# A change to a kernel

A Trainium2 kernel in raw Bass for eight cores. Each change is traced through the code before it is run; then its result is given, and at the end why.

## The inputs

From the reference program:

~~~python
D_MODEL = 1024
BATCH = 8
SEQ = 2048
DEPTH = 2
D_CONV = 512
CONV_WIDTH = 3
N_HEADS = 8
QK_NOPE = 64
QK_ROPE = 32
V_HEAD = 64
Q_LORA = 384
KV_LORA = 256
ROPE_THETA = 10000.0
Q_BLOCK = 128
D_FF = 2816
N_EXPERTS = 8
TOP_K = 2
D_FF_EXPERT = 1408
N_DENSE = (DEPTH + 1) // 2
N_MOE = DEPTH // 2
EPS = 1e-6
IN_WIDTHS = (D_CONV, D_CONV, D_CONV, Q_LORA, KV_LORA, QK_ROPE, D_MODEL, D_MODEL)
D_IN = sum(IN_WIDTHS)
def setup_inputs(seed: int = 0) -> dict:
    key = jax.random.key(seed)
    ks = jax.random.split(key, 24)
    f32 = jnp.float32
    def nrm(k, shape, fan_in):
        return jax.random.normal(k, shape, f32) * (fan_in ** -0.5)
    def gain(k, shape):
        return 1.0 + 0.02 * jax.random.normal(k, shape, f32)
    x = jax.random.normal(ks[0], (BATCH, SEQ, D_MODEL), f32)
    offset = jax.random.randint(ks[1], (BATCH, 1), 0, 1024, dtype=jnp.int32)
    positions = offset + jnp.arange(SEQ, dtype=jnp.int32)[None, :]
    return {
        "x": x,
        "positions": positions,
        "attn_norm": gain(ks[2], (DEPTH, D_MODEL)),
        "w_in": nrm(ks[3], (DEPTH, D_MODEL, D_IN), D_MODEL),
        "conv_w": nrm(ks[4], (DEPTH, CONV_WIDTH, D_CONV), CONV_WIDTH),
        "w_conv_out": nrm(ks[5], (DEPTH, D_CONV, D_MODEL), D_CONV),
        "q_norm": gain(ks[6], (DEPTH, Q_LORA)),
        "w_uq": nrm(ks[7], (DEPTH, Q_LORA, N_HEADS * (QK_NOPE + QK_ROPE)), Q_LORA),
        "kv_norm": gain(ks[8], (DEPTH, KV_LORA)),
        "w_ukv": nrm(ks[9], (DEPTH, KV_LORA, N_HEADS * (QK_NOPE + V_HEAD)), KV_LORA),
        "w_mla_out": nrm(ks[10], (DEPTH, N_HEADS * V_HEAD, D_MODEL), N_HEADS * V_HEAD),
        "w_o": nrm(ks[11], (DEPTH, D_MODEL, D_MODEL), D_MODEL),
        "ffn_norm": gain(ks[12], (DEPTH, D_MODEL)),
        "w_gate": nrm(ks[13], (N_DENSE, D_MODEL, D_FF), D_MODEL),
        "w_up": nrm(ks[14], (N_DENSE, D_MODEL, D_FF), D_MODEL),
        "w_down": nrm(ks[15], (N_DENSE, D_FF, D_MODEL), D_FF),
        "router": nrm(ks[16], (N_MOE, D_MODEL, N_EXPERTS), D_MODEL),
        "w_gate_e": nrm(ks[17], (N_MOE, N_EXPERTS, D_MODEL, D_FF_EXPERT), D_MODEL),
        "w_up_e": nrm(ks[18], (N_MOE, N_EXPERTS, D_MODEL, D_FF_EXPERT), D_MODEL),
        "w_down_e": nrm(ks[19], (N_MOE, N_EXPERTS, D_FF_EXPERT, D_MODEL), D_FF_EXPERT),
        "final_norm": gain(ks[20], (D_MODEL,)),
    }
~~~

## The kernel

This version passes the check below. Parts that the changes do not touch are left out, as marked.

~~~python
import contextlib
import math
import numpy as np
import concourse.bass as bass
import concourse.mybir as mybir
from concourse.bass_utils import run_bass_kernel_spmd
F32 = mybir.dt.float32
BF16 = mybir.dt.bfloat16
I32 = mybir.dt.int32
ALU = mybir.AluOpType
AF = mybir.ActivationFunctionType
AX = mybir.AxisListType
D = 1024
S = 2048
KC = 8
TT = 512
NT = 4
NH = 8
DIN = 4256
DFF = 2816
DFE = 1408
NE = 8
EPS = 1e-6
NV = 80
SCALE = 1.0 / math.sqrt(96.0)
ARENA_BYTES = 145440
GSZ = (6, 5)
LAYERS = (0, 1)
T4 = range(NT)
NF = 11
CAP = 2048
UNIT = 256
BIGS = 8
SMALLS = 7
NPOS = 2 * BIGS + SMALLS
XG_ROWS = NE * CAP + 2 * UNIT
C_REV, C_EOFF, C_THR, C_IOTA8, C_E, C_LT, C_OFF4, C_PART, C_IOTA64, C_X, C_X256, C_END = (
    128, 136, 144, 152, 160, 168, 232, 236, 237, 301, 316, 331)
BLOCKS = []
for _i in range(BIGS):
    BLOCKS.append((len(BLOCKS), 2 * _i, 4))
    if _i < SMALLS:
        BLOCKS.append((len(BLOCKS), 2 * BIGS + _i, 2))
NB = len(BLOCKS)
SLOT = [b // 2 % 2 for b in range(NB)]
SLOT_USERS = [[b for b in range(NB) if SLOT[b] == z] for z in range(2)]
GU_OF = (0, 0, 1, 1, 1, 1, 2, 2, 2, 2, 2)
GU_PART = [[f for f in range(NF) if GU_OF[f] == q] for q in range(3)]
CASTS = [("gu", e, f, 1) for e in range(NE) for f in range(NF)] + [
    ("d", e, f, 3 if f == 8 else 2) for e in range(NE) for f in (0, 2, 4, 6, 8)]
FILL = XG_ROWS // 512
AWAY = 65536
class Signal:
    def __init__(self, sem, events, step=1):
        self.sem = sem
        self.at = {}
        for e in events:
            self.at[e] = (len(self.at) + 1) * step
    def __getitem__(self, event):
        return self.at[event]
def tsl(t):
    return slice(t * TT, (t + 1) * TT)
def kview(w2d):
    return w2d.rearrange("(c p) n -> p c n", p=128)
# ... lines 65 to 78 left out
STATS = stat_groups()
STAT_INFO = {g: (n, feat) for g, n, feat in STATS}
def woven(g, n, pieces):
    out = [("sq", g, 0), ("sq", g, 1)]
    for i in range(n):
        out += pieces[i:i + 1]
        out.append(("sum", g, i))
        if i + 2 < n:
            out.append(("sq", g, i + 2))
    return out + pieces[n:]
def normed(g):
    return [("norm", g, k) for k in range(KC)]
def latent_steps(t):
    kv, q, nxt = ("kv", t), ("q", t), ("A", t + 1)
    out = [("lat", t, 3), ("lat", t, 4), ("sq", kv, 0), ("sq", kv, 1), ("lat", t, 0), ("sum", kv, 0), ("lat", t, 1),
           ("sum", kv, 1), ("rstd", kv), ("ckvn", t), ("lat", t, 2), ("sq", q, 0), ("sq", q, 1), ("kr", t, 0), ("sum", q, 0),
           ("sq", q, 2), ("sum", q, 1), ("k", t, 0), ("sum", q, 2), ("rstd", q), ("cqn", t)]
    out += [("k", t, i) for i in range(1, 4)]
    for g in range(2):
        out += [("qp", t, 2 * g), ("qp", t, 2 * g + 1), ("rope", t, g)]
    pieces = [("v", t, i) for i in range(4)] + [("qn", t, i) for i in range(4)]
    if t + 1 == NT:
        return out + pieces
    return out + woven(nxt, 8, pieces) + [("rstd", nxt)] + normed(nxt)
COST = {"lat": 8, "kr": 8, "k": 2, "v": 2, "qn": 3, "qp": 3, "sum": 1}
DENSE = [(s[0], *s[1:]) for t in T4 for s in latent_steps(t) if s[0] in ("lat", "kr", "k", "v", "qn", "qp")]
DENSE_NO = {k: n for n, k in enumerate(DENSE)}
Q_SLOTS = 12
ITEMS = [(t, h, kc) for t in T4 for h in range(NH) for kc in range(4 * t + 4)]
def mixer_steps():
# ... lines 109 to 112 left out
    total = {t: sum(COST.get(s[0], 0) for s in f) for t, f in fills.items()}
    for i in range(len(ITEMS) + 2):
        if i < len(ITEMS):
            yield ("score", i)
        if i >= 2:
# ... lines 118 to 120 left out
            place = (h * nk + kc + 1) / (NH * nk)
            fill = fills[t + 1]
            while fill and done[t + 1] <= total[t + 1] * place / 0.85:
                step = fill.pop(0)
                done[t + 1] += COST.get(step[0], 0)
                yield step
# ... lines 127 to 133 left out
MIXER = list(mixer_steps())
# ... lines 135 to 151 left out
def ffn_chunks():
    g = 0
    for e in range(2):
        c0 = 0
        for size in GSZ:
            for cc in range(size):
                yield g, size, cc, c0 + cc, e
            c0 += size
            g += 1
def down_order(g):
    if g < 3:
        return [(j, t) for j in range(KC) for t in T4]
    return [(j, t) for t in T4 for j in range(KC)]
def n_items(qt):
    return NH * (4 * qt + 4)
def build_nc():
    nc = bass.Bass("TRN2", target_bir_lowering=False)
    def din(name, shape, dt=F32):
        return nc.dram_tensor(name, list(shape), dt, kind="ExternalInput").ap()
# ... lines 171 to 189 left out
    out_d = nc.dram_tensor("out", [S, D], F32, kind="ExternalOutput").ap()
    WGUB = [nc.dram_tensor(f"WGUB{q}", [NE * 128, len(fs) * 2 * D], BF16).ap() for q, fs in enumerate(GU_PART)]
    WDB = nc.dram_tensor("WDB", [NE * 128, NF * D], BF16).ap()
    XG = nc.dram_tensor("XG", [XG_ROWS, D], BF16).ap()
    YD = nc.dram_tensor("YD", [NPOS * UNIT, D], F32).ap()
    XD = nc.dram_tensor("XD", [S, D], F32).ap()
    XND = nc.dram_tensor("XND", [2, NT, 128, KC * TT], BF16).ap()
    TABD = nc.dram_tensor("TABD", [2, 16, S], F32).ap()
    with contextlib.ExitStack() as es:
        XRES = es.enter_context(nc.sbuf_tensor("XRES", [128, KC, S], F32))
        VECS = es.enter_context(nc.sbuf_tensor("VECS", [128, NV], F32))
        CB = es.enter_context(nc.sbuf_tensor("CB", [128, 384], BF16))
        ONESB = es.enter_context(nc.sbuf_tensor("ONESB", [128, 128], BF16))
        ZB = es.enter_context(nc.sbuf_tensor("ZB", [128, 256], BF16))
        ARENA = es.enter_context(nc.sbuf_tensor("ARENA", [128, ARENA_BYTES // 2], BF16))
        PS = [es.enter_context(nc.psum_tensor(f"PS{i}", [128, 512], F32)) for i in range(8)]
        def signal(name, events, step=1):
            return Signal(es.enter_context(nc.semaphore(name)), list(events), step)
        IDENTB = CB[:, 0:128]
        TRIB = CB[:, 128:256]
        EARLIER = CB[:, 256:384]
        def view(off, shape, dt):
            n = int(np.prod(shape))
            esz = 4 if dt in (F32, I32) else 2
            assert off % 4 == 0 and off + n * esz <= ARENA_BYTES, (off, shape, ARENA_BYTES)
            a = ARENA[:, off // 2: off // 2 + n * esz // 2]
            if dt != BF16:
                a = a.bitcast(dt)
            if len(shape) == 2:
                a = a.rearrange("p (a b) -> p a b", a=shape[0])
            elif len(shape) == 3:
                a = a.rearrange("p (a b c) -> p a b c", a=shape[0], b=shape[1])
            return a
        class Alloc:
            def __init__(self, start=0):
                self.off = start
            def get(self, shape, dt):
                n = int(np.prod(shape))
                esz = 4 if dt in (F32, I32) else 2
                v = view(self.off, shape, dt)
                self.off += (n * esz + 63) // 64 * 64
                return v
        al = Alloc()
        HN = al.get([KC, S], BF16)
        ATT = view(0, [4, S], BF16)
        QT = view(16384, [Q_SLOTS, TT], BF16)
        PT = [view(28672 + n * 1024, [TT], BF16) for n in range(4)]
        CONVIN = view(16384, [4, S], BF16)
        KT = al.get([NH, S], BF16)
        V = al.get([16, 4, 192], BF16)
        al.off += 32
        w1_off = al.off
        WIN = al.get([KC, 640], BF16)
        WKR = al.get([KC, 64], BF16)
        WKV = al.get([2, 1024], BF16)
        WQ = al.get([3, 1024], BF16)
        CQN = al.get([3, TT], BF16)
        XN = [al.get([KC, TT], BF16)]
        SQ = [al.get([TT], BF16) for _ in range(2)]
        RS = al.get([TT], F32)
        cf_off = al.off
        CF32 = al.get([4, TT], F32)
        CKVN = al.get([2, TT], BF16)
        COS = al.get([TT], F32)
        SIN = al.get([TT], F32)
        RDEN = al.get([TT], F32)
        RS_A = al.get([TT], F32)
        assert al.off <= ARENA_BYTES, al.off
        LAT_SLOT = (2, 3, 0, 0, 1)
        Q_T1, Q_T2 = (CF32[:, 2, :], CF32[:, 0, :]), (CF32[:, 3, :], CF32[:, 1, :])
        K_T1, K_T2 = (KT[96:128, n, 0:1024].bitcast(F32) for n in range(2))
        RT0, RT2, RT3 = (view(cf_off + n * 1024, [S // 8], F32) for n in range(3))
        RT1 = view(cf_off + 3072, [S // 8], I32)
        XN.append(view(cf_off + 8192, [KC, TT], BF16))
        WC = [view(o, [KC, 512], BF16) for o in (w1_off, w1_off + 8192, cf_off)]
        C_T2, CSB, C_T1 = (view(w1_off + 16384 + n * 2048, [TT], F32) for n in range(3))
        CU = view(81920, [4, TT + 2], F32)
        assert 81920 + 4 * (TT + 2) * 4 <= w1_off
        al = Alloc(32768)
        WGA = al.get([KC, 1024], BF16)
        WGB = al.get([KC, 1024], BF16)
        WCO = al.get([4, D], BF16)
        WMO = al.get([4, D], BF16)
        assert al.off <= 81920
        WO = view(w1_off, [KC, D], BF16)
        MERGED = view(cf_off, [KC, TT], BF16)
        G_SG = [CSB, C_T1]
        al = Alloc(32768)
        HB = [al.get([GSZ[n], S], BF16) for n in range(2)]
        F_SG = [al.get([TT], F32) for _ in range(2)]
        assert al.off <= 81920
        WGU = [(view(o, [KC, 128], BF16), view(o + 2048, [KC, 128], BF16)) for o in (81920, 86016, cf_off)]
        WDS = [view(cf_off + 4096 + n * 2048, [D], BF16) for n in range(6)]
        al = Alloc()
        CF = al.get([C_END], F32)
        IDENTF = CF[:, 0:128]
        ROUT = al.get([KC, NE], F32)
        GR = al.get([KC, NE], F32)
        LG = al.get([6, 4 * NE], F32)
        SM = al.get([4, 4], F32)
        DM = al.get([16], F32)
        MASK = al.get([16 * NE], BF16)
        BASE = al.get([17, NE], F32)
        SLF = al.get([2, 16], F32)
        SLI = al.get([2, 16], I32)
        T64 = [al.get([8, 8], F32) for _ in range(3)]
        POS = al.get([8, 8], F32)
        PO = al.get([2, NE], F32)
        TV = al.get([27, NE], F32)
        ROWS = al.get([2, 16], F32)
        AWAYF = al.get([16], F32)
        XIDX = al.get([NB, 4], I32)
        WIDX = al.get([NB], I32)
        YIDX = al.get([2, 16], I32)
        EU = al.get([3, 32], F32)
        EUI = al.get([32], I32)
        COMB = al.get([4, 16], F32)
        SS = al.get([3, 16], F32)
        F1_SQ = [al.get([TT], BF16) for _ in range(2)]
        F1_RS = al.get([TT], F32)
        XB = al.get([KC, TT], BF16)
        HMID = al.get([NF, TT], BF16)
        M_SG = [al.get([TT], F32) for _ in range(2)]
        YS = [al.get([D], F32) for _ in range(2)]
        XS = [al.get([D], BF16) for _ in range(4)]
        gu_off = al.off
        GUR = [al.get([NF * 2 * D], BF16) for _ in range(2)]
        assert al.off <= ARENA_BYTES, al.off
        DR = [XRES[:].rearrange("p c s -> p (c s)")[:, z * NF * 512:(z + 1) * NF * 512].bitcast(BF16) for z in range(2)]
        LOOK = HMID.rearrange("p a b -> p (a b)")[:, 0:4096].bitcast(F32).rearrange("p (a b) -> p a b", a=32)
        TX = [HMID.rearrange("p a b -> p (a b)")[:, 4096 + 2 * NB * NE * i:4096 + 2 * NB * NE * (i + 1)].bitcast(F32).rearrange(
            "p (a b) -> p a b", a=NB) for i in range(6)]
        al = Alloc(gu_off + 14 * 4096)
        HNT = [al.get([KC, TT], BF16) for _ in range(2)]
        HT = [al.get([D], BF16) for _ in range(8)]
        assert al.off <= ARENA_BYTES, al.off
        al = Alloc(gu_off)
        YG = [al.get([2, D], F32) for _ in range(6)]
        XO = [al.get([D], F32) for _ in range(8)]
        GF = al.get([D], F32)
        assert al.off <= ARENA_BYTES, al.off
        JUNK = XB.rearrange("p a b -> p (a b)")[:, 0:D]
        SQ_OF = {"R": F1_SQ}
        RS_OF = {"kv": RS, "q": RS, "R": F1_RS}
        LT = [(l, t) for l in LAYERS for t in T4]
        LT = [(l, t) for l in LAYERS for t in T4]
# ... lines 336 to 349 left out
        wq_in = signal("wq_in", LAYERS, 16)
        v_ones = signal("v_ones", LAYERS)
        xn = signal("xn", [(g, k) for g, n, _ in STATS if g[1] == "A" for k in range(KC)])
        xnd_out = signal("xnd_out", LT, 16)
# ... lines 354 to 361 left out
        q_rope = signal("q_rope", [(l, t, g) for l, t in LT for g in range(2)])
        items = [(l, i) for l in LAYERS for i in range(len(ITEMS))]
        heads = [(l, t, h) for l in LAYERS for t in T4 for h in range(NH)]
        score = signal("score", items)
# ... lines 366 to 373 left out
        WGA_IN, WCO_IN, WMO_IN, WO_IN, WGB_IN = wmix_in
# ... lines 375 to 388 left out
        EV_NO = {k: n for n, k in enumerate(evs)}
        dns = [(g, j, t) for g in range(4) for j, t in down_order(g)]
        DN_NO = {k: n for n, k in enumerate(dns)}
# ... lines 392 to 395 left out
        silu = signal("silu", evs)
        hid = signal("hid", evs)
        down_ps = signal("down_ps", dns)
        ffn_res = signal("ffn_res", dns)
        cast = [signal(f"cast{i}", range(i, len(CASTS), 2), 16) for i in range(2)]
        z_set = signal("z_set", [0])
        z_done = [signal(f"z_done{i}", range(i, FILL, 2), 16) for i in range(2)]
        rout_in = signal("rout_in", range(2), 16)
        rout_g = signal("rout_g", [0])
# ... lines 405 to 423 left out
        BCP_NO = {k: n for n, k in enumerate(bcp)}
# ... lines 425 to 427 left out
        BF_NO = {k: n for n, k in enumerate(bf)}
# ... lines 429 to 432 left out
        YT_NO = {k: n for n, k in enumerate(yt)}
# ... lines 434 to 436 left out
        Y_NO = {k: n for n, k in enumerate(y_tiles)}
# ... lines 438 to 448 left out
        def vcol(i):
            return VECS[:, i:i + 1]
        def barrier(eng, works=True):
            if works:
                eng.drain().then_inc(stage_end.sem, 1)
            eng.wait_ge(stage_end.sem, 3)
        XT_V = xT.rearrange("(c p) s -> p c s", p=128)
        SQ_NO = {k: n for n, k in enumerate(squared.at)}
        SQ_KEYS = list(squared.at)
        GROUPS = [g for g, _, _ in STATS]
        def stat_src(g, i):
            if g[1] in ("kv", "q"):
                return CF32[:, LAT_SLOT[i + 3 if g[1] == "kv" else i], :]
            return XRES[:, i, tsl(g[2])]
# ... lines 463 to 499 left out
        def pe_sum(pe, g, i):
            n = STAT_INFO[g][0]
            at = GROUPS.index(g)
            if i == 0 and at > 0:
                pe.wait_ge(logged.sem, logged[GROUPS[at - 1]])
            pe.wait_ge(squared.sem, squared[g, i])
            pe.matmul(PS[7][:], lhsT=ONESB[:], rhs=SQ_OF.get(g[1], SQ)[SQ_NO[g, i] % 2], start=i == 0, stop=i == n - 1,
                      skip_group_check=True).then_inc(summed.sem, 1)
        def act_stats(act, g):
            for i in range(STAT_INFO[g][0]):
                act_square(act, g, i)
            act_rstd(act, g)
        def pe_stats(pe, g):
            for i in range(STAT_INFO[g][0]):
                pe_sum(pe, g, i)
        def xn_of(st, t):
            return XN[0] if st == "A" else XN[t % 2]
        def pe_acc(pe, out, pairs, ready=None):
            n = len(pairs)
            for i, (lhsT, rhs) in enumerate(pairs):
                if ready is not None:
                    ready(i)
                last = pe.matmul(out, lhsT=lhsT, rhs=rhs, start=i == 0, stop=i == n - 1, skip_group_check=True)
            return last
        def dense_bank(l, key):
            return PS[5 + (l * len(DENSE) + DENSE_NO[key]) % 2]
        def pe_mixer(pe, l):
            def dense(key, out, pairs, ready=None):
                no = DENSE_NO[key]
                if no >= 2:
                    pe.wait_ge(dense_out.sem, dense_out[l, DENSE[no - 2]])
                elif l > 0:
                    pe.wait_ge(dense_out.sem, dense_out[l - 1, DENSE[no - 2]])
                pe_acc(pe, out, pairs, ready).then_inc(dense_ps.sem, 1)
# ... lines 534 to 538 left out
            for step in MIXER:
# ... lines 540 to 585 left out
                elif what == "pv":
# ... lines 587 to 589 left out
                    if kc == 0:
                        if h == 0 and t == 0:
                            pe.wait_ge(v_ones.sem, v_ones[l])
                        if (t, h) >= (0, 2):
                            pe.wait_ge(att.sem, att[(l, t, h - 2) if h >= 2 else (l, t - 1, h + 6)])
# ... lines 595 to 597 left out
        def pe_conv(pe, l):
            for t in T4:
                xnt = xn_of("C", t)
                pe.wait_ge(xnd_in[t % 2].sem, xnd_in[t % 2][l, "C", t])
                for c in range(4):
                    for i in range(3):
                        if i == 0:
# ... lines 605 to 607 left out
                            elif c == 0:
                                pe.wait_ge(prob.sem, prob[l, len(ITEMS) - 1])
                            else:
                                pe.wait_ge(att.sem, att[l, NT - 1, NH - 1])
# ... lines 612 to 616 left out
        def pe_gates(pe, l):
            WO_BANKS = (0, 3, 1, 4)
# ... lines 619 to 661 left out
        def pe_ffn(pe):
            slots = []
            last = (0, "F", NT - 1)
            for n, (g, size, cc, f, e) in enumerate(ffn_chunks()):
# ... lines 666 to 670 left out
                for t in T4:
                    no = EV_NO[n, t]
                    pg = (no % 2) * 2
                    if no >= 2:
                        pe.wait_ge(hid.sem, hid[evs[no - 2]])
                    for i in range(2):
                        if no < 2:
# ... lines 678 to 684 left out
                if cc == size - 1:
                    for s in slots:
                        pe.wait_ge(wd_in[s % 6].sem, wd_in[s % 6][s])
                    for j, t in down_order(g):
                        no = DN_NO[g, j, t]
                        if j == 0:
                            pe.wait_ge(hid.sem, hid[n, t])
                        if no >= 2:
                            pe.wait_ge(ffn_res.sem, ffn_res[dns[no - 2]])
# ... lines 694 to 697 left out
        def pe_residual(pe, i):
            for x in range(2):
                if i > 0:
                    pe.wait_ge(xt_sb.sem, xt_sb[i - 1, x])
                for k in range(4):
                    mm = pe.transpose(PS[2 + x][:, k * 128:(k + 1) * 128], XRES[:, 4 * x + k, i * 128:(i + 1) * 128], IDENTF)
                mm.then_inc(xt_ps.sem, 1)
        def pe_rank(pe, t):
            if t > 0:
                pe.wait_ge(rank.sem, rank[t - 1, 4])
            pe.wait_ge(route.sem, route[t, 14])
            mask = MASK[:, t * 4 * NE:(t + 1) * 4 * NE]
            pe.matmul(PS[6][:, 0:32], lhsT=EARLIER, rhs=mask, start=True, stop=True, skip_group_check=True)
            pe.matmul(PS[6][:, 32:64], lhsT=ONESB[:], rhs=mask, start=True, stop=True, skip_group_check=True
                      ).then_inc(rank_ps.sem, 1)
# ... lines 713 to 794 left out
        def act_tables(act):
            for i, tab in enumerate((RT2, RT3)):
                act.wait_ge(rope_arg.sem, rope_arg[7 + 6 * i])
                act.activation(out=tab, in_=tab, func=AF.Sin).then_inc(rope_sin.sem, 1)
# ... lines 799 to 825 left out
        def act_conv(act, l):
            act.wait_ge(cu_zero.sem, cu_zero[l])
            for t in T4:
                for c in range(4):
                    act.wait_ge(conv_ps.sem, conv_ps[l, t, c, 0])
                    if (t, c) > (0, 0):
                        act.wait_ge(conv_v.sem, conv_v[(l, t, c - 1, 0) if c else (l, t - 1, 3, 0)])
                    act.copy(out=CSB, in_=PS[3 * (c % 2)][:]).then_inc(conv_c.sem, 1)
# ... lines 834 to 849 left out
        def act_ffn(act):
            last = (0, "F", NT - 1)
            for n in chunks:
                for t in T4:
# ... lines 854 to 860 left out
                    if no >= 2:
                        act.wait_ge(hid.sem, hid[evs[no - 2]])
                    act.activation(out=F_SG[no % 2], in_=PS[(no % 2) * 2][:], func=AF.Silu).then_inc(silu.sem, 1)
            act_stats(act, (1, "A", 0))
        def act_route(act):
            def residual(i):
                if i >= 2:
                    act.wait_ge(xd_out[i % 2].sem, xd_out[i % 2][i - 2])
                for x in range(2):
                    act.wait_ge(xt_ps.sem, xt_ps[i, x])
                    act.copy(out=YS[i % 2][:, x * TT:(x + 1) * TT], in_=PS[2 + x][:]).then_inc(xt_sb.sem, 1)
# ... lines 872 to 885 left out
            def gather(b):
                w = 128 * BLOCKS[b][2]
                for c in range(4):
                    act.wait_ge(xb_ps.sem, xb_ps[b, c])
                    if b > 0 and c == 0:
                        act.wait_ge(m_ps.sem, m_ps[b - 1, NF - 1, 1])
                    bank = PS[6 + BCP_NO[b, c] % 2][:].bitcast(BF16).rearrange("p (x s) -> p x s", x=2)
                    act.copy(out=XB[:, 2 * c:2 * c + 2, 0:w], in_=bank[:, :, 0:w]).then_inc(xb_sb.sem, 1)
# ... lines 894 to 905 left out
        def act_output(act):
            for i in tiles16:
                act.wait_ge(mix_y.sem, mix_y[i, 1])
                act.activation(out=JUNK, in_=XO[i % 8], func=AF.Square, accum_out=SS[:, 0, i:i + 1]).then_inc(ss_sum.sem, 1)
                act.wait_ge(ss_sum.sem, ss_sum[i])
                act.activation(out=SS[:, 1, i:i + 1], in_=SS[:, 0, i:i + 1], func=AF.Ln, bias=EPS, scale=1.0 / D
                               ).then_inc(ss_log.sem, 1)
                act.wait_ge(ss_log.sem, ss_log[i])
                act.activation(out=SS[:, 2, i:i + 1], in_=SS[:, 1, i:i + 1], func=AF.Exp, scale=-0.5).then_inc(ss_rs.sem, 1)
        def dve_tables(dve):
            dve.wait_ge(const_in.sem, const_in[1])
            dve.tensor_copy(out=RT0, in_=RT1).then_inc(rope_arg.sem, 1)
            dve.wait_ge(rope_arg.sem, rope_arg[0])
            dve.tensor_scalar(out=RT0, in0=RT0, scalar1=vcol(74), scalar2=None, op0=ALU.mult).then_inc(rope_arg.sem, 1)
            for i, (tab, shift) in enumerate(((RT2, 0.0), (RT3, math.pi / 2))):
                dve.wait_ge(rope_arg.sem, rope_arg[1 + 6 * i])
                dve.tensor_scalar(out=tab, in0=RT0, scalar1=shift, scalar2=1.0 / (2 * math.pi), op0=ALU.add, op1=ALU.mult
                                  ).then_inc(rope_arg.sem, 1)
                dve.wait_ge(rope_arg.sem, rope_arg[2 + 6 * i])
                dve.tensor_copy(out=RT1, in_=tab).then_inc(rope_arg.sem, 1)
                dve.wait_ge(rope_arg.sem, rope_arg[3 + 6 * i])
                dve.tensor_copy(out=tab, in_=RT1).then_inc(rope_arg.sem, 1)
                dve.wait_ge(rope_arg.sem, rope_arg[4 + 6 * i])
                dve.scalar_tensor_tensor(out=tab, in0=tab, scalar=-2 * math.pi, in1=RT0, op0=ALU.mult, op1=ALU.add
                                         ).then_inc(rope_arg.sem, 1)
                dve.wait_ge(rope_arg.sem, rope_arg[5 + 6 * i])
                dve.tensor_scalar(out=tab, in0=tab, scalar1=shift, scalar2=3.1415925, op0=ALU.add, op1=ALU.min
                                  ).then_inc(rope_arg.sem, 1)
                dve.wait_ge(rope_arg.sem, rope_arg[6 + 6 * i])
                dve.tensor_scalar(out=tab, in0=tab, scalar1=-3.1415925, scalar2=None, op0=ALU.max).then_inc(rope_arg.sem, 1)
        def dve_norm(dve, g, k):
            l, st, t = g
# ... lines 938 to 954 left out
        def dve_mixer(dve, l):
# ... lines 956 to 958 left out
            for step in MIXER:
# ... lines 960 to 962 left out
                elif what in ("lat", "kr", "k", "v", "qn"):
# ... lines 964 to 972 left out
                    elif what == "kr":
# ... lines 974 to 978 left out
                        dve.wait_ge(dense_out.sem, dense_out[l, step])
                        dve.tensor_tensor(out=KT[64:96, 0, tsl(t)], in0=K_T1, in1=K_T2, op=ALU.add).then_inc(k_rot.sem, 1)
                    elif what == "k":
                        dve.tensor_copy(out=KT[0:64, 2 * i, tsl(t)], in_=bank[0:64, :])
                        dve.tensor_copy(out=KT[0:64, 2 * i + 1, tsl(t)], in_=bank[64:128, :]).then_inc(dense_out.sem, 1)
                    elif what == "v":
                        dve.tensor_copy(out=V[:, 4 * t + i, :, :].rearrange("p a (x e) -> p a x e", e=64)[:, :, 0:3:2, :],
                                        in_=bank[:].rearrange("p (a x e) -> p a x e", a=4, x=2)).then_inc(dense_out.sem, 1)
                    else:
# ... lines 988 to 991 left out
                        dve.tensor_copy(out=QT[0:64, at % Q_SLOTS, :], in_=bank[0:64, :])
                        dve.tensor_copy(out=QT[0:64, at % Q_SLOTS + 1, :], in_=bank[64:128, :]).then_inc(dense_out.sem, 1)
                elif what == "ckvn":
                    t = step[1]
# ... lines 996 to 1063 left out
        def dve_gates(dve, l):
            WO_BANKS = (0, 3, 1, 4)
# ... lines 1066 to 1087 left out
            def v3(i):
                return LG[:, i, :].rearrange("p (b e) -> p b e", e=NE)
            def bc(ap2):
                return ap2.unsqueeze(2).to_broadcast([128, 4, NE])
# ... lines 1092 to 1119 left out
            def v3(i):
                return LG[:, i, :].rearrange("p (b e) -> p b e", e=NE)
# ... lines 1122 to 1144 left out
        TABLE_IDX = 66
        def dve_table(dve):
            at = [0]
            def follows():
                if at[0] > 0:
                    dve.wait_ge(table.sem, table[at[0] - 1])
                at[0] += 1
            def tt(out, in0, in1, op):
                follows()
                dve.tensor_tensor(out=out, in0=in0, in1=in1, op=op).then_inc(table.sem, 1)
            def ts(out, in0, s1, s2, op0, op1):
                follows()
                dve.tensor_scalar(out=out, in0=in0, scalar1=s1, scalar2=s2, op0=op0, op1=op1).then_inc(table.sem, 1)
            def stt(out, in0, scalar, in1, op0, op1):
                follows()
                dve.scalar_tensor_tensor(out=out, in0=in0, scalar=scalar, in1=in1, op0=op0, op1=op1).then_inc(table.sem, 1)
            def total(out, in_):
                follows()
                dve.reduce_sum(out=out, in_=in_, axis=AX.X).then_inc(table.sem, 1)
            def by_e(row):
                return row.unsqueeze(2).to_broadcast([128, 8, 8])
            def by_u(row):
                return row.unsqueeze(1).to_broadcast([128, 8, 8])
            def const(c, n):
                return CF[:, c:c + n]
# ... lines 1170 to 1225 left out
            def by_b(row):
                return row.unsqueeze(1).to_broadcast([128, NB, NE])
            def of_b(col):
                return col.unsqueeze(2).to_broadcast([128, NB, NE])
# ... lines 1230 to 1247 left out
            tt(T64[0][:, 0, 0:SMALLS], pairs[:, :, 0], pairs[:, :, 1], ALU.is_equal)
            tt(away_small, away_small, T64[0][:, 0, 0:SMALLS], ALU.max)
            ts(away, away, float(AWAY), None, ALU.mult, ALU.bypass)
            stt(away, expert, 128.0, away, ALU.mult, ALU.add)
            ts(WIDX, away, const(C_PART, 1), None, ALU.add, ALU.bypass)
            tt(XIDX, start.unsqueeze(2).to_broadcast([128, NB, 4]),
               const(C_OFF4, 4).unsqueeze(1).to_broadcast([128, NB, 4]), ALU.add)
            assert at[0] == TABLE_IDX
            tt(ta, by_u(const(C_IOTA8, 8)), by_e(two_p), ALU.is_lt)
            tt(tb, by_u(const(C_IOTA8, 8)), by_e(lo), ALU.add)
            tt(tb, tb, by_e(single), ALU.subtract)
            tt(tb, tb, ta, ALU.mult)
            tt(POS, tb, by_e(single), ALU.add)
            assert at[0] == len(table.at), at
        def dve_lookup(dve):
            sl = SLF.rearrange("p a b -> p (a b)")
# ... lines 1264 to 1268 left out
            dve.scalar_tensor_tensor(out=EU[:, 1, :], in0=EU[:, 0, :], scalar=-float(UNIT), in1=sl, op0=ALU.mult, op1=ALU.add
                                     ).then_inc(look.sem, 1)
            dve.tensor_tensor(out=LOOK, in0=CF[:, C_IOTA64:C_IOTA64 + 64].unsqueeze(1).to_broadcast([128, 32, 64]),
                              in1=EU[:, 0, :].unsqueeze(2).to_broadcast([128, 32, 64]), op=ALU.is_equal
                              ).then_inc(look.sem, 1)
            dve.wait_ge(table.sem, table[len(table.at) - 1])
            dve.wait_ge(look.sem, look[3])
            dve.tensor_tensor(out=LOOK, in0=LOOK, in1=POS.rearrange("p a b -> p (a b)").unsqueeze(1).to_broadcast(
                [128, 32, 64]), op=ALU.mult).then_inc(look.sem, 1)
            dve.wait_ge(look.sem, look[4])
# ... lines 1279 to 1282 left out
        def dve_weights(dve):
            dve.wait_ge(comb.sem, comb[0])
            dve.tensor_scalar(out=COMB[:, 1, :], in0=COMB[:, 0, :], scalar1=1.0, scalar2=None, op0=ALU.add
                              ).then_inc(comb.sem, 1)
            dve.wait_ge(comb.sem, comb[1])
            dve.reciprocal(out=COMB[:, 2, :], in_=COMB[:, 1, :]).then_inc(comb.sem, 1)
            dve.wait_ge(comb.sem, comb[2])
            dve.tensor_tensor(out=COMB[:, 3, :], in0=COMB[:, 0, :], in1=COMB[:, 2, :], op=ALU.mult).then_inc(comb.sem, 1)
        def dve_ffn(dve):
            for n, (g, size, cc, f, e) in enumerate(ffn_chunks()):
                for t in T4:
# ... lines 1294 to 1298 left out
                    dve.tensor_tensor(out=HB[g % 2][:, cc, tsl(t)], in0=F_SG[no % 2], in1=PS[(no % 2) * 2 + 1][:],
                                      op=ALU.mult).then_inc(hid.sem, 1)
                    if n == 0 and t == 1:
                        for k in range(KC):
# ... lines 1303 to 1311 left out
        def dve_moe(dve):
            dve.memset(BASE[:, 0, :], 0.0).then_inc(base_0.sem, 1)
            dve.wait_ge(rout_in.sem, rout_in[1])
            dve.tensor_tensor(out=GR, in0=ROUT, in1=VECS[:, 24:32].unsqueeze(2).to_broadcast([128, KC, NE]),
                              op=ALU.mult).then_inc(rout_g.sem, 1)
            for t in T4:
# ... lines 1318 to 1349 left out
            def final(i):
                dve.wait_ge(ss_rs.sem, ss_rs[i])
                dve.scalar_tensor_tensor(out=XO[i % 8], in0=XO[i % 8], scalar=SS[:, 2, i:i + 1], in1=GF, op0=ALU.mult,
                                         op1=ALU.mult).then_inc(fin.sem, 1)
# ... lines 1354 to 1366 left out
        def pool_w1(pool, l):
            pool.dma_start(out=WIN, in_=kview(w_in[l])[:, :, 1536:2176]).then_inc(w1_in.sem, 16)
            pool.dma_start(out=WKR, in_=kview(wkr[l])).then_inc(w1_in.sem, 16)
            pool.dma_start(out=WKV, in_=kview(w_ukv[l])).then_inc(w1_in.sem, 16)
            pool.dma_start(out=WQ, in_=kview(w_uq[l])).then_inc(wq_in.sem, 16)
        def pool_mixer(pool, l):
            pool.wait_ge(dense_ps.sem, dense_ps[l, DENSE[-1]])
            pool.wait_ge(q_rope.sem, q_rope[l, NT - 1, 1])
            for i, col in enumerate((512, 1024, 0)):
                pool.dma_start(out=WC[i], in_=kview(w_in[l])[:, :, col:col + 512]).then_inc(wc_in[i].sem, 16)
        def pool_gates(pool, l):
            pool.wait_ge(pv.sem, pv[l, len(ITEMS) - 1])
            pool.dma_start(out=WGA, in_=kview(w_in[l])[:, :, 2208:3232]).then_inc(WGA_IN.sem, 16)
            pool.dma_start(out=WGB, in_=kview(w_in[l])[:, :, 3232:4256]).then_inc(WGB_IN.sem, 16)
            pool.dma_start(out=WCO, in_=kview(w_conv_out[l])).then_inc(WCO_IN.sem, 16)
            pool.dma_start(out=WMO, in_=kview(w_mla_out[l])).then_inc(WMO_IN.sem, 16)
            pool.wait_ge(conv_v.sem, conv_v[l, NT - 1, 3, 4])
            pool.dma_start(out=WO, in_=kview(w_o[l])).then_inc(WO_IN.sem, 16)
        casts_done = [0]
        def pool_casts(pool, count):
            for i in range(casts_done[0], min(casts_done[0] + count, len(CASTS))):
                what, e, f, n = CASTS[i]
                row = (e * NF + f) * 128
                if what == "gu":
                    col = GU_PART[GU_OF[f]].index(f) * 2 * D
                    src, dst = wgu_e[row:row + 128, :], WGUB[GU_OF[f]][e * 128:(e + 1) * 128, col:col + 2 * D]
                else:
                    src = wd_e[row:row + n * 128, :].rearrange("(f p) d -> p f d", p=128)
                    dst = WDB[e * 128:(e + 1) * 128, f * D:(f + n) * D].rearrange("p (f d) -> p f d", f=n)
                if i >= 2:
                    pool.wait_ge(cast[i % 2].sem, cast[i % 2][i - 2])
                pool.dma_start(out=dst, in_=src).then_inc(cast[i % 2].sem, 16)
            casts_done[0] = min(casts_done[0] + count, len(CASTS))
        def pool_ffn(pool):
            group_of = [g for g, *_ in ffn_chunks()]
            for n, (g, size, cc, f, e) in enumerate(ffn_chunks()):
                col = e * DFE + f * 128
                if n == 2:
                    pool_casts(pool, 24)
                    pool.wait_ge(wo_ps.sem, wo_ps[0, NT - 1, KC - 1])
                if n >= 3:
                    pool.wait_ge(gu_ps.sem, gu_ps[n - 3, NT - 1, 1])
                pool.dma_start(out=WGU[n % 3][0], in_=kview(w_gate[0])[:, :, col:col + 128]).then_inc(wgu_in[n % 3].sem, 16)
                pool.dma_start(out=WGU[n % 3][1], in_=kview(w_up[0])[:, :, col:col + 128]).then_inc(wgu_in[n % 3].sem, 16)
                for m in (() if n < 2 else (0, 1, 2) if n == 2 else (n,)):
                    if m >= 6:
                        pool.wait_ge(down_ps.sem, down_ps[dns[DN_NO[group_of[m - 6] + 1, 0, 0] - 1]])
                    row = (m // NF) * DFE + (m % NF) * 128
                    pool.dma_start(out=WDS[m % 6], in_=w_down[0, row:row + 128, :]).then_inc(wd_in[m % 6].sem, 16)
                if n == 3:
                    pool_w1(pool, 1)
                if n >= 3:
                    pool_casts(pool, 3)
        def pool_scatter(pool):
            assert casts_done[0] == len(CASTS)
            for i in range(2):
                pool.wait_ge(cast[i].sem, cast[i][max(cast[i].at)])
            for i in range(2):
                pool.wait_ge(z_done[i].sem, z_done[i][max(z_done[i].at)])
            for t in T4:
                pool.wait_ge(rank.sem, rank[t, 10])
                for b in range(4):
                    pool.wait_ge(ht_sb.sem, ht_sb[t, b])
                    for x in range(2):
                        col = SLI[:, x, 4 * t + b:4 * t + b + 1]
                        pool.indirect_dma_start(out=XG[:, :], out_offset=bass.IndirectOffsetOnAxis(ap=col, axis=0),
                                                in_=HT[(t % 2) * 4 + b], in_offset=None).then_inc(scat[t % 2].sem, 16)
        def pool_moe(pool):
            limit = pool.to_reg(NE * 128 - 1)
            def weights(dst, src, col):
                return pool.indirect_dma_start(out=dst, out_offset=None, in_=src[:, :],
                                               in_offset=bass.IndirectOffsetOnAxis(ap=col, axis=0),
                                               bounds_check=limit, oob_is_err=False)
            def rows(dst, src, col):
                return pool.indirect_dma_start(out=dst, out_offset=None, in_=src[:, :],
                                               in_offset=bass.IndirectOffsetOnAxis(ap=col, axis=0))
            def tokens(b):
                if b > 0:
                    pool.wait_ge(xb_ps.sem, xb_ps[b - 1, 3])
                for i in range(BLOCKS[b][2]):
                    rows(XS[i], XG, XIDX[:, b, i:i + 1]).then_inc(xs_in.sem, 16)
            def gate_up(b, before):
                z = SLOT[b]
                for q, fs in enumerate(GU_PART):
                    if before is not None:
                        pool.wait_ge(m_ps.sem, m_ps[before, fs[-1], 1])
                    weights(GUR[z][:, fs[0] * 2 * D:(fs[-1] + 1) * 2 * D], WGUB[q], WIDX[:, b:b + 1]
                            ).then_inc(gur_in[z][q].sem, 16)
            def down(b, before):
                z = SLOT[b]
                if before is not None:
                    pool.wait_ge(y_ps.sem, y_ps[before, BLOCKS[before][2] - 1, 1])
                weights(DR[z], WDB, WIDX[:, b:b + 1]).then_inc(dr_in[z].sem, 16)
# ... lines 1460 to 1481 left out
        def pool_output(pool):
            pool.wait_ge(look.sem, look[6])
            for z in range(2):
                last = [k for n, k in enumerate(y_tiles) if n % 2 == z][-1]
                pool.wait_ge(y_out[z].sem, y_out[z][last])
            for i in tiles16:
                if i >= 6:
                    pool.wait_ge(mix_y.sem, mix_y[i - 6, 1])
                for x in range(2):
                    pool.indirect_dma_start(out=YG[i % 6][:, x, :], out_offset=None, in_=YD[:, :],
                                            in_offset=bass.IndirectOffsetOnAxis(ap=YIDX[:, x, i:i + 1], axis=0)
                                            ).then_inc(yg_in[i % 6].sem, 16)
        @block.tensor
        def _(pe):
            pe.wait_ge(const_in.sem, const_in[1])
            pe.wait_ge(cb_in.sem, cb_in[0])
            for l in LAYERS:
                pe_mixer(pe, l)
                pe_conv(pe, l)
                pe_gates(pe, l)
                if l == 0:
                    pe_ffn(pe)
            barrier(pe)
            pe_route(pe)
            pe_moe(pe)
        @block.scalar
        def _(act):
            act.wait_ge(const_in.sem, const_in[1])
            act_tables(act)
            for l in LAYERS:
                act_mixer(act, l)
                act_conv(act, l)
                act_gates(act, l)
                if l == 0:
                    act_ffn(act)
            barrier(act)
            act_route(act)
            act_moe(act)
            act_output(act)
        @block.vector
        def _(dve):
            dve.memset(ONESB[:], 1.0).then_inc(ones_set.sem, 1)
            dve.memset(ZB[:], 0.0).then_inc(z_set.sem, 1)
            dve_tables(dve)
            for l in LAYERS:
                dve_mixer(dve, l)
                dve_conv(dve, l)
                dve_gates(dve, l)
                if l == 0:
                    dve_ffn(dve)
            barrier(dve)
            dve_moe(dve)
            dve_output(dve)
        @block.gpsimd
        def _(pool):
            pool.dma_start(out=CB[:], in_=cb_d[:]).then_inc(cb_in.sem, 16)
            pool_w1(pool, 0)
            for l in LAYERS:
                if l == 1:
                    pool.wait_ge(down_ps.sem, down_ps[dns[-1]])
                pool.memset(V[:, :, :, 64:128].rearrange("p a b e -> p (a b) e"), 1.0).then_inc(v_ones.sem, 1)
                if l == 0:
                    pool.wait_ge(x_in[3].sem, 16)
                pool_casts(pool, 30 if l == 0 else len(CASTS))
                pool_mixer(pool, l)
                pool_gates(pool, l)
                if l == 0:
                    pool_ffn(pool)
            pool_scatter(pool)
            pool_moe(pool)
            pool_output(pool)
        @block.sync
        def _(sp):
            sp.dma_start(out=RT1, in_=posrep[:, :]).then_inc(const_in.sem, 16)
            sp.dma_start(out=VECS[:], in_=vecs_d[:]).then_inc(const_in.sem, 16)
            def tables(l, t):
                for i, tab in enumerate((SIN, COS)):
                    sp.dma_start(out=tab, in_=TABD[i][:, tsl(t)].unsqueeze(0).to_broadcast([8, 16, TT])
                                 ).then_inc(cs_in.sem, 16)
            for t in T4:
                if t > 0:
                    sp.wait_ge(x_in[t - 1].sem, 16)
# ... lines 1564 to 1570 left out
            for l in LAYERS:
# ... lines 1572 to 1574 left out
                for t in T4:
                    if t > 0:
                        sp.wait_ge(q_rope.sem, q_rope[l, t - 1, 1])
                        tables(l, t)
                    sp.wait_ge(xn.sem, xn[(l, "A", t), KC - 1])
                    sp.dma_start(out=XND[l, t], in_=XN[0].rearrange("p c s -> p (c s)")).then_inc(xnd_out.sem, 16)
                    sp.wait_ge(k_rot.sem, k_rot[l, t])
                    sp.dma_start(out=KT[64:96, 1:NH, tsl(t)], in_=KT[64:96, 0:1, tsl(t)].to_broadcast([32, NH - 1, TT])
                                 ).then_inc(kr_in.sem, 16)
                for st in "CG":
                    for t in T4:
                        if (st, t) == ("C", 0):
                            sp.wait_ge(dense_ps.sem, dense_ps[l, ("kr", NT - 1, 0)])
                            sp.wait_ge(xnd_out.sem, xnd_out[l, NT - 1])
                        elif (st, t) == ("C", 1):
                            sp.wait_ge(pv.sem, pv[l, len(ITEMS) - 1])
                            sp.wait_ge(att.sem, att[l, NT - 1, NH - 1])
                        elif st == "C":
                            sp.wait_ge(conv_ps.sem, conv_ps[l, t - 2, 3, 2])
                        elif t < 2:
                            sp.wait_ge(conv_ps.sem, conv_ps[l, t + 2, 3, 2])
                        else:
                            sp.wait_ge(gate_ps.sem, gate_ps[l, t - 2, KC - 1, 1])
                        sp.dma_start(out=xn_of(st, t).rearrange("p c s -> p (c s)"), in_=XND[l, t]).then_inc(xnd_in[t % 2].sem, 16)
                if l == 0:
                    sp.wait_ge(z_set.sem, z_set[0])
                    sp.wait_ge(hid.sem, hid[0, 0])
                    for n in range(FILL):
                        if n >= 2:
                            sp.wait_ge(z_done[n % 2].sem, z_done[n % 2][n - 2])
                        sp.dma_start(out=XG[n * 512:(n + 1) * 512, :].rearrange("(p a) (b d) -> p (a b) d", p=128, d=256),
                                     in_=ZB[:].unsqueeze(1).to_broadcast([128, 16, 256])
                                     ).then_inc(z_done[n % 2].sem, 16)
            sp.wait_ge(stage_end.sem, 3)
            sp.dma_start(out=CF, in_=cf_d[:]).then_inc(rout_in.sem, 16)
            sp.dma_start(out=ROUT, in_=router[0].rearrange("(c p) e -> p c e", p=128)).then_inc(rout_in.sem, 16)
            for i in tiles16:
                sp.wait_ge(xt_sb.sem, xt_sb[i, 1])
                sp.dma_start(out=XD[i * 128:(i + 1) * 128, :], in_=YS[i % 2]).then_inc(xd_out[i % 2].sem, 16)
            for b, first, nt in BLOCKS:
                if b == NB - 1:
                    sp.wait_ge(m_ps.sem, m_ps[b, NF - 1, 1])
                    sp.dma_start(out=GF, in_=gfin.to_broadcast([128, D])).then_inc(gf_in.sem, 16)
                    for i in range(2):
                        sp.wait_ge(xd_out[i].sem, xd_out[i][14 + i])
# ... lines 1620 to 1633 left out
            for z in range(6):
                sp.wait_ge(out_done[z].sem, out_done[z][max(out_done[z].at)])
    return nc
def _host_consts():
# ... lines 1638 to 1660 left out
def _expert_rows(gate, up):
    both = np.stack([np.asarray(gate, np.float32)[0], np.asarray(up, np.float32)[0]], axis=1)
    both = both.reshape(NE, 2, KC, 128, NF, 128).transpose(0, 4, 3, 1, 2, 5)
    return np.ascontiguousarray(both).reshape(NE * DFE, 2 * D)
def _shared_inputs(inp):
    f = lambda a: np.ascontiguousarray(np.asarray(a, dtype=np.float32))
    vecs = np.zeros((128, NV), np.float32)
    def put(col, v):
        v = np.asarray(v, np.float32).reshape(-1, 128)
        vecs[:, col:col + v.shape[0]] = v.T
# ... lines 1671 to 1679 left out
    vecs[:, 74] = np.tile(inv_freq, 8)
    vecs[:, 75] = np.tile(np.repeat(np.array([-1.0, 1.0], np.float32), 16), 4)
# ... lines 1682 to 1715 left out
~~~

## The check

Each version is built for the chip and then run in the instruction-level simulator with its race detector on. The run must end, and the outputs must be finite and agree with the reference within bounds. A version can fail by a data race, a semaphore race, a deadlock, NaN or inf, wrong values, a read of memory that it has not written, or a refusal by the build. The simulator fills memory that was never written with NaN and refuses most reads of bytes that still belong to an earlier tile.

## Change 1, to the kernel above

~~~diff
--- before.py
+++ after.py
@@ -49,6 +49,7 @@
 CASTS = [("gu", e, f, 1) for e in range(NE) for f in range(NF)] + [
     ("d", e, f, 3 if f == 8 else 2) for e in range(NE) for f in (0, 2, 4, 6, 8)]
 FILL = XG_ROWS // 512
+FILL_AT = (0, 0, 4, 12, FILL)
 AWAY = 65536
 class Signal:
     def __init__(self, sem, events, step=1):
@@ -200,7 +201,6 @@
         VECS = es.enter_context(nc.sbuf_tensor("VECS", [128, NV], F32))
         CB = es.enter_context(nc.sbuf_tensor("CB", [128, 384], BF16))
         ONESB = es.enter_context(nc.sbuf_tensor("ONESB", [128, 128], BF16))
-        ZB = es.enter_context(nc.sbuf_tensor("ZB", [128, 256], BF16))
         ARENA = es.enter_context(nc.sbuf_tensor("ARENA", [128, ARENA_BYTES // 2], BF16))
         PS = [es.enter_context(nc.psum_tensor(f"PS{i}", [128, 512], F32)) for i in range(8)]
         def signal(name, events, step=1):
@@ -257,6 +257,7 @@
         assert al.off <= ARENA_BYTES, al.off
         LAT_SLOT = (2, 3, 0, 0, 1)
         Q_T1, Q_T2 = (CF32[:, 2, :], CF32[:, 0, :]), (CF32[:, 3, :], CF32[:, 1, :])
+        ZB = KT[96:128, 2, 0:D]
         K_T1, K_T2 = (KT[96:128, n, 0:1024].bitcast(F32) for n in range(2))
         RT0, RT2, RT3 = (view(cf_off + n * 1024, [S // 8], F32) for n in range(3))
         RT1 = view(cf_off + 3072, [S // 8], I32)
@@ -1376,6 +1377,9 @@
                 pool.dma_start(out=WC[i], in_=kview(w_in[l])[:, :, col:col + 512]).then_inc(wc_in[i].sem, 16)
         def pool_gates(pool, l):
             pool.wait_ge(pv.sem, pv[l, len(ITEMS) - 1])
+            if l == 1:
+                for i in range(2):
+                    pool.wait_ge(z_done[i].sem, z_done[i][max(z_done[i].at)])
             pool.dma_start(out=WGA, in_=kview(w_in[l])[:, :, 2208:3232]).then_inc(WGA_IN.sem, 16)
             pool.dma_start(out=WGB, in_=kview(w_in[l])[:, :, 3232:4256]).then_inc(WGB_IN.sem, 16)
             pool.dma_start(out=WCO, in_=kview(w_conv_out[l])).then_inc(WCO_IN.sem, 16)
@@ -1402,7 +1406,7 @@
             for n, (g, size, cc, f, e) in enumerate(ffn_chunks()):
                 col = e * DFE + f * 128
                 if n == 2:
-                    pool_casts(pool, 24)
+                    pool_casts(pool, 40)
                     pool.wait_ge(wo_ps.sem, wo_ps[0, NT - 1, KC - 1])
                 if n >= 3:
                     pool.wait_ge(gu_ps.sem, gu_ps[n - 3, NT - 1, 1])
@@ -1415,8 +1419,6 @@
                     pool.dma_start(out=WDS[m % 6], in_=w_down[0, row:row + 128, :]).then_inc(wd_in[m % 6].sem, 16)
                 if n == 3:
                     pool_w1(pool, 1)
-                if n >= 3:
-                    pool_casts(pool, 3)
         def pool_scatter(pool):
             assert casts_done[0] == len(CASTS)
             for i in range(2):
@@ -1521,7 +1523,6 @@
         @block.vector
         def _(dve):
             dve.memset(ONESB[:], 1.0).then_inc(ones_set.sem, 1)
-            dve.memset(ZB[:], 0.0).then_inc(z_set.sem, 1)
             dve_tables(dve)
             for l in LAYERS:
                 dve_mixer(dve, l)
@@ -1542,8 +1543,14 @@
                 pool.memset(V[:, :, :, 64:128].rearrange("p a b e -> p (a b) e"), 1.0).then_inc(v_ones.sem, 1)
                 if l == 0:
                     pool.wait_ge(x_in[3].sem, 16)
-                pool_casts(pool, 30 if l == 0 else len(CASTS))
+                    pool_casts(pool, 30)
+                else:
+                    pool.wait_ge(v_ones.sem, v_ones[l])
+                    pool.memset(ZB, 0.0).then_inc(z_set.sem, 1)
+                    pool_casts(pool, len(CASTS))
                 pool_mixer(pool, l)
+                if l == 0:
+                    pool_casts(pool, 16)
                 pool_gates(pool, l)
                 if l == 0:
                     pool_ffn(pool)
@@ -1554,6 +1561,14 @@
         def _(sp):
             sp.dma_start(out=RT1, in_=posrep[:, :]).then_inc(const_in.sem, 16)
             sp.dma_start(out=VECS[:], in_=vecs_d[:]).then_inc(const_in.sem, 16)
+            def fill(n0, n1):
+                for n in range(n0, n1):
+                    if n == 0:
+                        sp.wait_ge(z_set.sem, z_set[0])
+                    if n >= 2:
+                        sp.wait_ge(z_done[n % 2].sem, z_done[n % 2][n - 2])
+                    sp.dma_start(out=XG[n * 512:(n + 1) * 512, :].rearrange("(p a) d -> p a d", p=32),
+                                 in_=ZB.unsqueeze(1).to_broadcast([32, 16, D])).then_inc(z_done[n % 2].sem, 16)
             def tables(l, t):
                 for i, tab in enumerate((SIN, COS)):
                     sp.dma_start(out=tab, in_=TABD[i][:, tsl(t)].unsqueeze(0).to_broadcast([8, 16, TT])
@@ -1581,6 +1596,8 @@
                     sp.wait_ge(k_rot.sem, k_rot[l, t])
                     sp.dma_start(out=KT[64:96, 1:NH, tsl(t)], in_=KT[64:96, 0:1, tsl(t)].to_broadcast([32, NH - 1, TT])
                                  ).then_inc(kr_in.sem, 16)
+                    if l == 1:
+                        fill(FILL_AT[t], FILL_AT[t + 1])
                 for st in "CG":
                     for t in T4:
                         if (st, t) == ("C", 0):
@@ -1596,15 +1613,6 @@
                         else:
                             sp.wait_ge(gate_ps.sem, gate_ps[l, t - 2, KC - 1, 1])
                         sp.dma_start(out=xn_of(st, t).rearrange("p c s -> p (c s)"), in_=XND[l, t]).then_inc(xnd_in[t % 2].sem, 16)
-                if l == 0:
-                    sp.wait_ge(z_set.sem, z_set[0])
-                    sp.wait_ge(hid.sem, hid[0, 0])
-                    for n in range(FILL):
-                        if n >= 2:
-                            sp.wait_ge(z_done[n % 2].sem, z_done[n % 2][n - 2])
-                        sp.dma_start(out=XG[n * 512:(n + 1) * 512, :].rearrange("(p a) (b d) -> p (a b) d", p=128, d=256),
-                                     in_=ZB[:].unsqueeze(1).to_broadcast([128, 16, 256])
-                                     ).then_inc(z_done[n % 2].sem, 16)
             sp.wait_ge(stage_end.sem, 3)
             sp.dma_start(out=CF, in_=cf_d[:]).then_inc(rout_in.sem, 16)
             sp.dma_start(out=ROUT, in_=router[0].rearrange("(c p) e -> p c e", p=128)).then_inc(rout_in.sem, 16)
~~~

### Trace

1. Hunks in order.
- Constants: `FILL_AT = (0, 0, 4, 12, FILL)` is added.
- SBUF: the `ZB` tensor `[128, 256]` BF16 is dropped (512 bytes a partition).
- Views: `ZB = KT[96:128, 2, 0:D]`, inside the arena.
- `pool_gates`: at `l == 1`, waits on both `z_done` semaphores before the `WGA` load.
- `pool_ffn`: 40 casts at `n == 2` instead of 24; the 3 casts per later chunk are gone.
- Vector: the `ZB` memset is removed.
- gpsimd: at `l == 1`, a wait on `v_ones`, a memset of `ZB` with `z_set`, then the remaining casts; at `l == 0`, 16 casts after `pool_mixer`.
- SP: a new `fill(n0, n1)`, its calls in the layer-1 t loop, and the old fill block removed with its `z_set` and `hid` waits.

2. Address of the new `ZB`. `HN` takes 8*2048*2 = 32768 bytes, so `KT` starts at 32768 with 4096 bytes per head. Head 2, columns 0 to 1023, is bytes 40960 to 43008 on partitions 96 to 127. `KT` is a BF16 view, so `ZB` is [32, 1024] BF16 with unit step. A gpsimd memset of SBUF starting at partition 96 is an ordinary operand, not PSUM. Space falls, so no sum is needed.

3. Does anything in layer 1 write or read those bytes between the memset and the last fill? The `k` step writes `KT[0:64, ...]`. The rope add writes `KT[64:96, 0, tsl(t)]`. The SP copy writes `KT[64:96, 1:NH, tsl(t)]`. `K_T1, K_T2` use heads `for n in range(2)`, that is bytes 32768 to 34816 and 36864 to 38912. None reaches head 2 on partitions 96 to 127. `QT`, `PT`, `ATT` and `CONVIN` end at 32768 and `V` begins at 65536.
The score matmul is left out. In the passing version no printed line writes heads 2 to 7 on partitions 96 to 127 before layer 0's scores. NaN fill there would have spoiled a read of those rows; `SCALE` also uses 96. In any case a read of `ZB`'s own bytes would see zeros after the memset. No conflicting writer is printed.

4. Earlier owners of 40960 to 43008. `WGA` covers 32768 to 49152 in layer 0, and `HB[0]` covers 32768 to 57344 during the FFN. Is the memset ordered after them? Pool first executes `pool.wait_ge(down_ps.sem, down_ps[dns[-1]])` at `l == 1`. The last `down_ps` increment rides on the last down matmul. The Trainium skill, on the tensor engine, states that matmuls start and complete in program order, so all reads of `HB[0]` (groups 0 and 2) and of `WGA` are over. The Vector writes of `HB` come before, through `pe.wait_ge(hid.sem, hid[n, t])`. The new memset is behind that wait in Pool's own stream. Ordered.

5. Neighbours of the memset. Before it stands `pool.memset(V[...], 1.0).then_inc(v_ones.sem, 1)`, then `pool.wait_ge(v_ones.sem, v_ones[l])`. `v_ones` has events (0, 1), so the value awaited is 2, reached by that very memset. It cannot block. The two memsets touch disjoint bytes. `z_set` has one event, value 1, and the only printed increment is now Pool's; the Vector increment is gone, so no wait can be met by two sources among the printed lines.

6. First read of `ZB`. `FILL` = 16896 // 512 = 33. The calls are t=0: `fill(0, 0)`, empty; t=1: `fill(0, 4)`; t=2: `fill(4, 12)`; t=3: `fill(12, 33)`. Together they give 0 to 32 once each, in order.
At n=0 SP waits `z_set` for 1, then issues. Is an n=0 test enough for the later ones? They stand behind it on the same SP stream, so the written bytes are already complete. The old wait on `hid[0, 0]` served no buffer of the fill: the fill reads `ZB` and writes `XG` only.

7. Semaphore arithmetic of the fill. n=0 and n=1 issue freely; n=2 waits `z_done[0]` for 16; n=17 waits `z_done[1][15]` = 8*16 = 128; n=32 waits `z_done[0][30]` = 256 and raises it to 272. Even events number 17, odd 16. Each semaphore has one transfer in flight. The Trainium skill's DMA page warns that two transfers sharing a semaphore can let a wait pass early; here the n-2 wait comes before the issue, so that warning does not apply.

8. Shapes. `XG[n*512:(n+1)*512, :]` with p=32 becomes [32, 16, 1024]; n=32 ends at row 16896, the last row. The source `ZB.unsqueeze(1).to_broadcast([32, 16, D])` is [32, 16, 1024], partition in dim 0, a zero step inside. Both sides have a slowest dim of 32, so 16 engines share 512 runs of 2 KiB, 33 descriptors each with the completion one, far under 65,535. The DMA page allows a source to repeat, and the destination names each element once. All 32 partitions and 1024 columns were written by the memset.

9. The next owner of the bytes at layer 1 is `WGA`. Pool waits `pv` for the last item, then `z_done[0]` for 272 and `z_done[1]` for 256, and only then starts `WGA`. A full count means that every transfer has landed, so its reads of `ZB` are finished. `WGB` starts at 49152. The later arena users (`CF`, `XB` and others) sit behind `stage_end`, which PE, ACT and DVE raise after gates that need `WGA`. `XG`'s scatter still waits on both `z_done` maxima.

10. Can the new waits form a cycle? SP in layer 1 at t=1 waits for `z_set`. Pool produces it after layer 0's FFN, which needs nothing from SP in layer 1. Pool in `pool_gates(1)` waits for the last fill, issued after `k_rot[1, 3]`. That needs layer-1 dense work, whose weights came from `pool_w1(pool, 1)` at n=3 of the FFN, and `v_ones[1]`, raised before Pool's casts. Neither needs `WGA`.
SP's fills finish by their own DMAs, so `tables(1, 2)`, `tables(1, 3)` and the "C" loads are delayed but not blocked. `pool_mixer(1)` waits `dense_ps` and `q_rope`, which lean on SP's tables, and of Pool's signals SP there waits only for the already raised `z_set`. No cycle.

11. Casts. `len(CASTS)` = 88 + 40 = 128. Layer 0: 30, then 16 gives 46, then 40 gives 86. Layer 1 asks for 128 and is cut by `min` to 42 more: 128. The assert in `pool_scatter` holds. Cast 46 waits `cast[0][44]` = 23*16 = 368, issued earlier on Pool; chains stay unbroken across calls. Their reads and writes are DRAM only, and `pool_scatter` waits for the last of both parities before any consumer. The 16 casts between `pool_mixer(0)` and `pool_gates(0)` need no other engine, so they only delay `WGA`.

12. Removed code: does any other printed line use the old 128-partition `ZB[:]`? Only the removed memset and the removed fill did. Whether an omitted line uses it cannot be told; the omitted parts are marked as untouched by the changes.

13. Weighing. No fault was found in values, order, counts or bounds. The riskiest new access is the `ZB` memset in bytes that `HB[0]` held and `WGA` later takes. The `down_ps[dns[-1]]` wait closes the front and the two `z_done` waits in `pool_gates` close the back. Forecast: the version runs and agrees with the reference; the leftover doubt is in the omitted score lines and omitted uses of `KT`'s spare partitions.

Verdict before the run: it passes the check (chance of passing: 91 in 100).

### Result

The version passed the check. It also gave the right result on a Trainium2 chip.

## Why change 1 passed

A near version failed with a data race:

~~~text
RaceCondition: Single-core race (core 0)
WRITE(ARENA) without proper synchronization with prior op READ(ARENA) that updates z_done1 to 256, but this WRITE only waited on z_done1 >= 96. Both are SDMA packets (numbered per (queue, engine) ring, over the whole run, in the order their producers registered them): prior is packets on HWDGE queue of SP (qSPDynamicHW) engines 0,1,2,3,4,5,6,7,8,9,10,11,12,13,14,15 (#79 on engine 0); current is packets on SWDGE queue 0 (qPoolDynamic) engines 0,1,2,3,4,5,6,7,8,9,10,11,12,13,14,15 (#214 on engine 0): different DMA queues, and nothing but a waited semaphore orders packets across queues. Remedy: w [cut]
[cut]
~~~

From that version to this one:

~~~diff
--- before.py
+++ after.py
@@ -1378,4 +1378,7 @@
         def pool_gates(pool, l):
             pool.wait_ge(pv.sem, pv[l, len(ITEMS) - 1])
+            if l == 1:
+                for i in range(2):
+                    pool.wait_ge(z_done[i].sem, z_done[i][max(z_done[i].at)])
             pool.dma_start(out=WGA, in_=kview(w_in[l])[:, :, 2208:3232]).then_inc(WGA_IN.sem, 16)
             pool.dma_start(out=WGB, in_=kview(w_in[l])[:, :, 3232:4256]).then_inc(WGB_IN.sem, 16)
~~~

The place most likely to break is the end of the life of `ZB`. It is `KT[96:128, 2, 0:D]`, bytes 40960 to 43008 of the arena on partitions 96 to 127, and `WGA` is loaded over bytes 32768 to 49152. The fills read `ZB` from SP's queue; `WGA` is written from Pool's queue. In the passing version Pool first runs `pool.wait_ge(z_done[i].sem, z_done[i][max(z_done[i].at)])` for both parities: 17 even fills give 272, 16 odd fills give 256. The full count means each fill has finished reading.

The near version lacks exactly these three lines. `pool.wait_ge(pv.sem, pv[l, len(ITEMS) - 1])` orders `WGA` after the scores and says nothing of the last fills. Its message names a READ of ARENA on `qSPDynamicHW` that brings `z_done1` to 256, the last odd fill (n=31), and a WRITE on `qPoolDynamic` covered only to 96, the sixth odd fill. The message does not print the destination, but the printed offsets fix it: of the loads that `pool_gates` issues after the differing lines, only `WGA` covers `ZB` (`WGB`, `WCO`, `WMO` and `WO` all start at 49152 or above), and `pool_scatter` waits for both full counts before any later Pool load.

The rule is in the message, and the Trainium skill's DMA page agrees: only a waited completion semaphore orders transfers on different queues. Before the change `ZB` was a tensor of its own, so no load could overwrite it.

The trace in hindsight. The forecast was right. Step 9 decided it: it names `WGA` as the next owner, the waits for 272 and 256, and why a full count ends the reads. Step 4 closes the front of the lifetime with `down_ps[dns[-1]]`. Recounted and correct: 33 fills, 17 even and 16 odd, rows to 16896, casts 30, 46, 86, 128, and 368 for cast 44.

No conclusion is false, but step 3 is loose in one detail: only `PT` and `CONVIN` end at 32768, while `QT` ends at 28672 and `ATT` at 16384, so none of them reaches `ZB`.

Step 3 rested on the left-out score lines, and step 12 on left-out uses of `ZB`. The simulator pass and the reported correct chip result settle both doubts for this version. No chip run of the near version is reported.

To carry over. When a source of DMA fills is moved from its own tensor into memory that a later load reuses, check that the load is ordered after the completion of every fill, as here, where the load's queue waits for the full count of the last fill on each of the two semaphores the fills alternate over.
